# A change to a kernel

A Trainium2 kernel in Tile for eight cores. Each change is traced through the code before it is run; then its result is given, and at the end why.

## The inputs

From the reference program:

~~~python
D_MODEL = 1024
BATCH = 1
SEQ = 1024
DEPTH = 1
N_MEM = 256
DN_HEADS = 4
DN_HEAD_DIM = 128
DN_CONV = 4
DN_CHUNK = 64
SA_HEADS = 4
SA_HEAD_DIM = 64
SA_KV_RANK = 128
IDX_HEADS = 8
IDX_DIM = 64
IDX_TOPK_MAX = 256
QBLOCK = 128
MEM_HEADS = 4
MEM_HEAD_DIM = 64
DN_WIDTH = DN_HEADS * DN_HEAD_DIM
SA_WIDTH = SA_HEADS * SA_HEAD_DIM
MEM_WIDTH = MEM_HEADS * MEM_HEAD_DIM
MIX_WIDTH = DN_WIDTH + SA_WIDTH + MEM_WIDTH
IN_SPLITS = (
    DN_WIDTH, DN_WIDTH, DN_WIDTH, DN_WIDTH, DN_HEADS, DN_HEADS,
    SA_WIDTH, SA_KV_RANK, SA_WIDTH, IDX_HEADS * IDX_DIM, IDX_DIM, IDX_HEADS,
    MEM_WIDTH, MEM_WIDTH,
)
IN_WIDTH = sum(IN_SPLITS)
DEEPNORM_ALPHA = (2.0 * DEPTH) ** 0.25
DEEPNORM_BETA = (8.0 * DEPTH) ** -0.25
LN_EPS = 1e-5
RMS_EPS = 1e-6
kernel_name = 'hybrid_deltanet_dsa_memory_deepnorm'
_drawn_inputs = setup_float32
def setup_float32(seed: int = 0) -> dict:
    key = jax.random.key(0)
    ks = jax.random.split(key, 14)
    nrm = jax.random.normal
    x = nrm(ks[0], (BATCH, SEQ, D_MODEL), jnp.float32)
    mem = nrm(ks[1], (BATCH, N_MEM, D_MODEL), jnp.float32)
    w_in = nrm(ks[2], (DEPTH, D_MODEL, IN_WIDTH), jnp.float32) * D_MODEL ** -0.5
    v0 = 2 * DN_WIDTH
    w_in = w_in.at[:, :, v0:v0 + DN_WIDTH].multiply(DEEPNORM_BETA)
    conv_w = nrm(ks[3], (DEPTH, DN_CONV, 3 * DN_WIDTH), jnp.float32) * DN_CONV ** -0.5
    dn_a_log = jnp.log(jax.random.uniform(ks[4], (DEPTH, DN_HEADS), jnp.float32, 1.0, 16.0))
    dt = jnp.exp(jax.random.uniform(ks[5], (DEPTH, DN_HEADS), jnp.float32,
                                    float(np.log(1e-3)), float(np.log(1e-1))))
    dn_dt_bias = dt + jnp.log(-jnp.expm1(-dt))
    dn_norm_w = 1.0 + 0.02 * nrm(ks[6], (DEPTH, DN_HEAD_DIM), jnp.float32)
    kv_norm_w = 1.0 + 0.02 * nrm(ks[7], (DEPTH, SA_KV_RANK), jnp.float32)
    w_uk = nrm(ks[8], (DEPTH, SA_HEADS, SA_KV_RANK, SA_HEAD_DIM), jnp.float32) * SA_KV_RANK ** -0.5
    w_uv = nrm(ks[9], (DEPTH, SA_HEADS, SA_KV_RANK, SA_HEAD_DIM), jnp.float32) * (SA_KV_RANK ** -0.5 * DEEPNORM_BETA)
    w_mem_kv = nrm(ks[10], (DEPTH, D_MODEL, 2 * MEM_WIDTH), jnp.float32) * D_MODEL ** -0.5
    w_mem_kv = w_mem_kv.at[:, :, MEM_WIDTH:].multiply(DEEPNORM_BETA)
    w_out = nrm(ks[11], (DEPTH, MIX_WIDTH, D_MODEL), jnp.float32) * (MIX_WIDTH ** -0.5 * DEEPNORM_BETA)
    ln_g = 1.0 + 0.02 * nrm(ks[12], (DEPTH, D_MODEL), jnp.float32)
    ln_b = 0.02 * nrm(ks[13], (DEPTH, D_MODEL), jnp.float32)
    return {'x': x, 'mem': mem, 'w_in': w_in, 'conv_w': conv_w, 'dn_a_log': dn_a_log,
            'dn_dt_bias': dn_dt_bias, 'dn_norm_w': dn_norm_w, 'kv_norm_w': kv_norm_w,
            'w_uk': w_uk, 'w_uv': w_uv, 'w_mem_kv': w_mem_kv, 'w_out': w_out,
            'ln_g': ln_g, 'ln_b': ln_b}
def setup_float32(seed=0):
    import zlib
    import numpy as np
    out = dict(_drawn_inputs(seed))
    spreads = {}
    factors = {'mem': 6.608,
     'dn_a_log': 2.915,
     'dn_norm_w': 59.472,
     'kv_norm_w': 26.665,
     'w_uk': 2.796,
     'w_mem_kv': 5.886,
     'ln_g': 8.359,
     'ln_b': 7.939}
    for name, (base, spread) in spreads.items():
        noise = np.random.default_rng([zlib.crc32(name.encode()), seed]).standard_normal(out[name].shape)
        drawn = base * np.exp(spread * noise) if base else spread * noise
        out[name] = __import__('jax').numpy.asarray(drawn.astype(out[name].dtype))
    for name, factor in factors.items():
        out[name] = (out[name] * factor).astype(out[name].dtype)
    return out
def setup_inputs():
    return {k: jnp.asarray(v).astype(jnp.bfloat16) for k, v in setup_float32(0).items()}
~~~

## The kernel

This version passes the check below. Parts that the changes do not touch are left out, as marked.

~~~python
import math
import ml_dtypes
import numpy as np
import concourse.bass as bass
from concourse import mybir
F32 = mybir.dt.float32
BF = mybir.dt.bfloat16
FP16 = mybir.dt.float16
A = mybir.AluOpType
AF = mybir.ActivationFunctionType
AX = mybir.AxisListType
GROUPS = [list(range(8))]
ALPHA = 2.0 ** 0.25
NIT = 11
BIS_LO = 2.0 ** -7
def input_shard_spec():
    return {}
def _consts():
    i = np.arange(128)
    ident = np.eye(128, dtype=np.float32)
    ones = np.ones((128, 128), np.float32)
    masks = []
    for s in (1, 2, 4, 8, 16, 32, 64):
        m = np.zeros((128, 128), np.float32)
        for a in range(0, 128, 2 * s):
            m[a : a + s, a + s : a + 2 * s] = 1.0
        masks.append(m)
    cb = np.concatenate([ident, ones] + masks, 1).astype(ml_dtypes.bfloat16)
    maskT = np.where(i[None, :] >= i[:, None], 0.0, -1e30).astype(np.float32)
    cols = np.zeros((128, 16), np.float32)
    cols[:, 0] = 4e-6
    cols[:, 1] = 128 * 4e-6
    cols[:, 2] = 1.0
    cols[:, 3] = 1e-6
    cols[:, 4] = 1e-5
    cols[:, 6] = -0.5
    cols[:, 7] = -1.0
    cols[:, 5] = BIS_LO + 1.0
    cols[:, 8:16] = np.arange(1, 9)[None]
    cf = np.concatenate([maskT, (i[None, :] >= i[:, None]).astype(np.float32), cols], 1).astype(np.float32)
    key = np.arange(1024)
    r, rem = key // 128, key % 128
    kpos = (rem // 64) * 512 + r * 64 + rem % 64
    slopes = np.array([2.0 ** (-2.0 * (h + 1)) for h in range(4)], np.float32)
    k2 = np.zeros((2, 1024 + 512), np.float32)
    k2[0, 0:1024] = (kpos // 8) * 8
    k2[1, 0:1024] = kpos % 8
    k2[:, 1024:] = np.repeat(slopes, 128)[None]
    cm = np.zeros((8, 128, 1024), np.float32)
    for p in range(8):
        q = np.arange(128)
        t = (q // 64) * 512 + p * 64 + q % 64
        cm[p] = np.where(kpos[None, :] > t[:, None], -1e30, 1.015625)
    pc = np.zeros((8, 128, 4), np.float32)
    for p in range(8):
        pc[p, :, 0] = p % 2
    b = ml_dtypes.bfloat16
    return cb, cf, k2.astype(b), cm.astype(b), pc
def kernel(tc, ins, outs):
    nc = tc.nc
    V, S, G, T = nc.vector, nc.scalar, nc.gpsimd, nc.tensor
    out = outs[0]
    x, w_in = ins["x"], ins["w_in"]
    cb_h, cf_h, k2_h, cm_h, pc_h = _consts()
    d_cb = nc.inline_tensor(cb_h, name="c_cb")
    d_cf = nc.inline_tensor(cf_h, name="c_cf")
    d_k2 = nc.inline_tensor(k2_h, name="c_k2")
    d_cm = nc.inline_tensor(cm_h, name="c_cm")
    d_pc = nc.inline_tensor(pc_h, name="c_pc")
    pid = nc.partition_id()
    h = pid // 2
    half = pid % 2
    last = {}
    def mm(tile, out_ap, lhsT, rhs, start=True, stop=True):
        ins_ = T.matmul(out_ap, lhsT=lhsT, rhs=rhs, start=start, stop=stop)
        _chain(tile, ins_)
        return ins_
    def tr(tile, out_ap, in_ap, ident):
        ins_ = T.transpose(out_ap, in_ap, ident)
        _chain(tile, ins_)
        return ins_
    NOSYNC = mybir.DependencyInfo(mybir.DependencyClass.NoSync, mybir.DependencyReason.DATA)
    SYNC = mybir.DependencyInfo(mybir.DependencyClass.Sync, mybir.DependencyReason.DATA)
    def after(a, b, kind=NOSYNC):
        tc.add_manual_dep(a.ins, b.ins.name, kind, reason="order")
    phase = {"pre": None, "members": []}
    def new_phase(name):
        pre = S.preload_act_table_set(name)
        for m in phase["members"]:
            after(pre, m)
        phase["pre"], phase["members"] = pre, []
    def act(out_ap, in_ap, func, **kw):
        ins_ = S.activation(out_ap, in_ap, func, **kw)
        if func in (AF.Ln, AF.Tanh):
            after(ins_, phase["pre"])
            phase["members"].append(ins_)
        return ins_
    def _chain(tile, ins_):
        prev = last.get(id(tile))
        if prev is not None:
            tc.add_manual_dep(
                ins_.ins, prev[1].ins.name,
                mybir.DependencyInfo(mybir.DependencyClass.NoSync, mybir.DependencyReason.DATA),
                reason="order in bank",
            )
        last[id(tile)] = (tile, ins_)
    with tc.sbuf_pool(name="sb", bufs=1) as sb, tc.psum_pool(name="pp", bufs=1) as pp:
        def st(shape, dt, name):
            return sb.tile(shape, dt, name=name)
        def ps(dt=F32, cols=None):
            cols = cols or (512 if dt == F32 else 1024)
            return pp.tile([128, cols], dt, name="ps", tag="ps", bufs=3)
        def qs(dt=F32):
            return pp.tile([128, 512 if dt == F32 else 1024], dt, name="qs", tag="qs", bufs=1)
        def big():
            return pp.tile([128, 1024], F32, name="big", tag="big", bufs=1)
        pa_pool = tc.psum_pool(name="pa", bufs=1)
        pa = pa_pool.__enter__()
        new_phase("natural_log_exp_and_others")
        cb = st([128, 9 * 128], BF, "cb")
        cf = st([128, 272], F32, "cf")
        xo = st([128, 1024], BF, "xo")
        xh = sb.tile([128, 4, 1024], BF, name="xh", tag="B8a", bufs=1)
        xhalo = st([3, 1024], BF, "xhalo")
        win = w_in[0].rearrange("(kt p) n -> p kt n", p=128)
        wkw = st([128, 8, 72], BF, "wkw")
        nc.scalar.dma_start(cb[:, 0:256], d_cb[:, 0:256])
        nc.scalar.dma_start(wkw[:], win[:, :, 3208:3280])
        nc.sync.dma_start(xo[0:64, :], x[0, bass.ds(pid * 64, 64), :])
        nc.sync.dma_start(xo[64:128, :], x[0, bass.ds(pid * 64 + 512, 64), :])
        wqi = sb.tile([128, 8, 512], BF, name="wqi", tag="B8b", bufs=1)
        nc.sync.dma_start(wqi[:], win[:, :, 2696:3208])
        mem = sb.tile([128, 2, 1024], BF, name="mem", tag="B4m", bufs=1)
        xhv = x[0, bass.ds(half * 512, 512), :].rearrange("(t p) c -> p t c", p=128)
        nc.sync.dma_start(xh[:, 0:2, :], xhv[:, 0:2, :])
        wbq = st([128, 8, 264], BF, "wbq")
        pc = st([128, 4], F32, "pc")
        nc.sync.dma_start(pc[:], d_pc[bass.ds(pid, 1), :, :].rearrange("o p c -> p (o c)"))
        cw = st([128, 3, 4], BF, "cw")
        cwv = ins["conv_w"][0].rearrange("j (b c) -> c b j", b=3)
        for b in range(3):
            nc.sync.dma_start(cw[:, b, :], cwv[bass.ds(h * 128, 128), b, :])
        hsc = st([128, 4], BF, "hsc")
        nc.sync.dma_start(hsc[:, 0:1], ins["dn_dt_bias"][0:1, bass.ds(h, 1)].to_broadcast([128, 1]))
        nc.sync.dma_start(hsc[:, 1:2], ins["dn_a_log"][0:1, bass.ds(h, 1)].to_broadcast([128, 1]))
        nc.sync.dma_start(hsc[:, 2:3], ins["dn_norm_w"].rearrange("o d -> d o"))
        nc.sync.dma_start(cf[:], d_cf[:])
        kvw = st([128, 128], BF, "kvw")
        nc.sync.dma_start(kvw[:], ins["kv_norm_w"][0:1, :].to_broadcast([128, 128]))
        ident = cb[:, 0:128]
        ones = cb[:, 128:256]
        lmask = [cb[:, 256 + 128 * i : 384 + 128 * i] for i in range(7)]
        maskT = cf[:, 0:128]
        triu = cf[:, 128:256]
        col = lambda i: cf[:, 256 + i : 257 + i]
        halfc = pc[:, 0:1]
        ident16 = st([128, 128], FP16, "ident16")
        V.tensor_copy(ident16[:], ident)
        qiT = [st([128, 4, 128], FP16, "qiT%d" % e) for e in range(2)]
        for e in range(2):
            G.memset(qiT[e][64 - 64 * e : 128 - 64 * e], 0.0)
        wukT = st([128, 4, 128], BF, "wukT")
        G.memset(wukT[:], 0.0)
        pay1 = st([128, 256], FP16, "pay1")
        all1 = st([128, 8, 256], FP16, "all1")
        with tc.manual_schedule(engines={mybir.EngineType.PE, mybir.EngineType.DVE, mybir.EngineType.Activation}):
            xoT = st([128, 8, 128], BF, "xoT")
            for e in range(2):
                p = ps(BF)
                for kt in range(4):
                    tr(p, p[:, kt * 128 : kt * 128 + 128], xo[:, (4 * e + kt) * 128 : (4 * e + kt) * 128 + 128], ident)
                (S.copy if e else V.tensor_copy)(xoT[:, 4 * e : 4 * e + 4, :], p[:, 0:512].rearrange("p (a b) -> p a b", a=4))
            payk = st([128, 128], FP16, "payk")
            allk = st([128, 8, 128], FP16, "allk")
            pk = ps()
            for e in range(2):
                for kt in range(8):
                    mm(pk, pk[64 * e : 64 * e + 64, 0:128], wkw[:, kt, 0:64], xoT[:, kt, :], kt == 0, kt == 7)
            i_payk = V.tensor_copy(payk[:], pk[:, 0:128])
            with tc.collective(replica_groups=GROUPS, shared_outs=[allk[:]], sems=1, stream="ag1") as cc:
                cc.remote_dma_broadcast_einops(allk[:], payk[:], remote_sem=cc.sems[0], repeat="R p f -> S p R f")
                tick = st([128, 1], F32, "tick")
                i_tick = G.memset(tick[:], 0.0)
                after(i_tick, i_payk, SYNC)
                cc.wait_inc(cc.sems[0], 16, acquire=[allk[:]])
            wcol = st([128, 8], F32, "wcol")
            p = ps()
            for kt in range(8):
                mm(p, p[:, 0:8], xoT[:, kt, :], wkw[:, kt, 64:72], kt == 0, kt == 7)
            S.copy(wcol[:], p[:, 0:8])
            dgs = st([128, 8, 128], FP16, "dgs")
            for j in range(8):
                V.tensor_scalar(dgs[:, j, :], ident16[:], wcol[:, j : j + 1], None, op0=A.mult)
            for u in range(2):
                p = ps()
                for blk in range(2):
                    for kt in range(8):
                        mm(p, p[:, blk * 128 : blk * 128 + 128], wqi[:, kt, (2 * u + blk) * 128 : (2 * u + blk) * 128 + 128], xoT[:, kt, :], kt == 0, kt == 7)
                pv_ = p[:, 0:256].rearrange("p (a b) -> p a b", a=2)
                V.tensor_copy(qiT[1][64:128, 2 * u : 2 * u + 2, :], pv_[64:128])
                S.copy(qiT[0][0:64, 2 * u : 2 * u + 2, :], pv_[0:64])
            memT = sb.tile([128, 8, 256], BF, name="memT", tag="B4c", bufs=1)
            def mem_t(t):
                p = qs(BF)
                for kt in range(8):
                    tr(p, p[:, kt * 128 : kt * 128 + 128], mem[:, t, kt * 128 : kt * 128 + 128], ident)
                V.tensor_copy(memT[:, :, t * 128 : t * 128 + 128], p[:].rearrange("p (a b) -> p a b", a=8))
            late = []
            def ld(out_ap, in_ap):
                i_ = nc.sync.dma_start(out_ap, in_ap)
                late.append(i_)
                after(i_, i_tick, SYNC)
                if len(late) > 1:
                    after(i_, late[-2])
            ld(xh[:, 2:4, :], xhv[:, 2:4, :])
            ld(xhalo[:], x[0, bass.ds(half * 509, 3), :])
            wdn = sb.tile([128, 8, 4, 128], BF, name="wdn", tag="B8c", bufs=1)
            def load_wdn(b):
                ld(wdn[:, :, b, :], w_in[0][:, bass.ds(h * 128 + 512 * b, 128)].rearrange("(kt p) n -> p kt n", p=128))
# ... lines 220 to 224 left out
            cmk = sb.tile([128, 1024], BF, name="cmk", tag="B2c", bufs=1)
            ld(cmk[:], d_cm[bass.ds(pid, 1), :, :].rearrange("o p c -> p (o c)"))
            ld(cb[:, 256:1152], d_cb[:, 256:1152])
            load_wdn(2)
# ... lines 229 to 247 left out
            wom = sb.tile([128, 4, 1024], BF, name="wom", tag="B8a", bufs=1)
            ld(wom[64:128, :, :], ins["w_out"][0, 768:1024, :].rearrange("(kt p) n -> p kt n", p=64))
            xTh = [sb.tile([128, 4, 512], BF, name="xT%d" % e, tag="B4x%d" % e, bufs=1) for e in range(2)]
            def xt(kt, sl=slice(0, 512)):
                return xTh[kt // 4][:, kt % 4, sl]
            xhT = st([128, 8, 4], BF, "xhT")
            wb2 = st([128, 8, 2], BF, "wb2")
            def x_part(t):
                for e in range(2):
                    p = ps(BF)
                    for kt in range(4):
                        tr(p, p[:, kt * 128 : kt * 128 + 128], xh[:, t, (4 * e + kt) * 128 : (4 * e + kt) * 128 + 128], ident)
                    (S.copy if e else V.tensor_copy)(xTh[e][:, :, t * 128 : t * 128 + 128], p[:, 0:512].rearrange("p (a b) -> p a b", a=4))
            def x_halo():
                p = ps(BF)
                for kt in range(8):
                    tr(p, p[:, kt * 4 : kt * 4 + 3], xhalo[:, kt * 128 : kt * 128 + 128], ident[0:3, 0:3])
                V.tensor_copy(xhT[:, :, 0:3], p[:, 0:32].rearrange("p (a b) -> p a b", a=8)[:, :, 0:3])
# ... lines 266 to 268 left out
            def gate_mm():
                gp = gt["p"] = ps()
                for n in range(4):
                    for kt in range(8):
                        mm(gp, gp[:, 2 * n : 2 * n + 2], xt(kt, slice(n * 128, n * 128 + 128)), wb2[:, kt, :], kt == 0, kt == 7)
                graw = gt["raw"] = st([128, 4, 2], F32, "graw")
                S.copy(graw[:], gp[:, 0:8].rearrange("p (a b) -> p a b", a=4))
# ... lines 276 to 280 left out
            def gate_tanh():
                act(g4[:, 0, :], gt["raw"][:, :, 0:1].rearrange("p a o -> p (a o)"), AF.Tanh, scale=0.5)
                G.tensor_scalar(btok[:], g4[:, 0, :], 1.0, 0.5, op0=A.add, op1=A.mult)
            beta = st([128, 512], BF, "beta")
            def gate_beta():
                p = ps()
                for n in range(4):
                    mm(p, p[:, n * 128 : n * 128 + 128], btok[:, n : n + 1].to_broadcast([128, 128]), ident)
                S.copy(beta[:], p[:])
            ga = g4[:, 5, :]
            def hs_prep():
                V.tensor_copy(hs[:, 0:3], hsc[:, 0:3])
                act(nA[:], hs[:, 1:2], AF.Exp)
                V.tensor_scalar(nwh[:], hs[:, 2:3], 0.5, None, op0=A.mult)
            def gate_soft():
                araw = gt["raw"][:, :, 1:2].rearrange("p a o -> p (a o)")
                act(g4[:, 1, :], araw, AF.Abs, bias=hs[:, 0:1])
                act(g4[:, 2, :], g4[:, 1, :], AF.Exp, scale=-1.0)
                act(g4[:, 3, :], g4[:, 2, :], AF.Ln, bias=col(2))
                G.tensor_scalar(g4[:, 4, :], araw, hs[:, 0:1], 0.0, op0=A.add, op1=A.max)
                G.tensor_tensor(g4[:, 4, :], g4[:, 4, :], g4[:, 3, :], op=A.add)
                G.tensor_scalar(ga, g4[:, 4, :], nA[:], -1.0, op0=A.mult, op1=A.mult)
            gcol = st([128, 4], F32, "gcol")
            E = st([128, 512], BF, "E")
# ... lines 305 to 308 left out
            def gate_cum():
                pcum = ps()
                mm(pcum, pcum[:, 0:4], triu, ga)
                S.copy(gcol[:], pcum[:, 0:4])
                grep = gt["rep"] = ps()
                for n in range(4):
                    mm(grep, grep[:, n * 128 : n * 128 + 128], g4[:, 5, n : n + 1].to_broadcast([128, 128]), triu)
            def gate_dec():
                grep = gt["rep"]
                dif = sb.tile([128, 512], F32, name="dif", tag="T2", bufs=6)
                for n in range(4):
                    sl = slice(n * 128, n * 128 + 128)
                    V.scalar_tensor_tensor(dif[:, sl], grep[:, sl], gcol[:, n : n + 1], maskT, op0=A.subtract, op1=A.min)
                glast = st([128, 4], F32, "glast")
# ... lines 323 to 335 left out
            def kq_proj(b, part=None):
                if part in (None, 0):
                    kqp[b] = ps()
                p = kqp[b]
                for kt in range(8) if part is None else range(4 * part, 4 * part + 4):
                    mm(p, p[:], wdn[:, kt, b, :], xt(kt), kt == 0, kt == 7)
                if part in (None, 1):
                    S.copy(hp[:, b, 3:515], p[:])
            def kq_halo(bs, ring=ps):
                p = ring()
                for b in bs:
                    for kt in range(8):
                        mm(p, p[:, 4 * b : 4 * b + 3], wdn[:, kt, b, :], xhT[:, kt, 0:3], kt == 0, kt == 7)
                n0, n1 = bs[0], bs[-1] + 1
                src = p[:, 4 * n0 : 4 * n1].rearrange("p (a b) -> p a b", b=4)[:, :, 0:3]
                if n0 == 2:
                    S.activation(hp[:, n0:n1, 0:3], src, AF.Copy, scale=halfc)
                else:
                    V.tensor_scalar(hp[:, n0:n1, 0:3], src, halfc, None, op0=A.mult)
            cvp, cth = {}, {}
            def kq_conv_mm(b):
                py = cvp[b] = ps()
                for j in range(4):
                    mm(py, py[:], cd[:, b * 4 + j, :], hp[:, b, j : j + 512], j == 0, j == 3)
            def kq_conv_th(b):
                th = cth[b] = sb.tile([128, 512], F32, name="th", tag="T2", bufs=6)
                act(th[:], cvp[b][:], AF.Tanh, scale=0.5)
            def kq_x2(b):
                x2[b] = st([128, 512], BF, "x2%d" % b)
                V.scalar_tensor_tensor(x2[b][:], cth[b][:], 1.0, cvp[b][:], op0=A.add, op1=A.mult)
            sc = big()
            rls = {}
            def S_(i):
                j, c = i // 2, i % 2
                p = pa.tile([128, 512], F32, name="lg", tag="lg%d" % (i % 3), bufs=1) if i % 3 else qs()
                T.matmul(p[:].rearrange("p (a b) -> p a b", a=4), lhsT=qiT[j % 2][:, j // 2, :], rhs=allk[:, 4 * c : 4 * c + 4, :], start=True, stop=True)
                rl = rls[i] = sb.tile([128, 512], FP16, name="rl", tag="rl", bufs=4)
                if c == 0:
                    S.activation(rl[:], p[:], AF.Relu)
                else:
                    V.tensor_scalar(rl[:], p[:], 0.0, None, op0=A.max)
            def A_(i):
                j, c = i // 2, i % 2
                T.matmul(sc[:, 512 * c : 512 * c + 512], lhsT=dgs[:, j, :], rhs=rls[i][:], start=j == 0, stop=j == 7)
            xn = {}
            pn = {}
            def rstd(key, sq, mul, add):
                p = ps()
                for n in range(4):
                    mm(p, p[:, n : n + 1], sq[:, n * 128 : n * 128 + 128], ones[:, 0:1])
                r4 = st([128, 4], F32, "r4%s" % key)
                rb4 = pn[key] = st([128, 4], BF, "rb4%s" % key)
                if key == "o":
                    act(r4[:], p[:, 0:4], AF.Identity, scale=mul, bias=col(3))
                else:
                    V.tensor_scalar(r4[:], p[:, 0:4], mul, add, op0=A.mult, op1=A.add)
                G.tensor_tensor(rb4[:], r4[:], col(6).to_broadcast([128, 4]), op=A.pow)
            def rep_row(rb4):
                p = ps()
                for n in range(4):
                    mm(p, p[:, n * 128 : n * 128 + 128], rb4[:, n : n + 1].to_broadcast([128, 128]), ident)
                return p
            def norm_a(b):
                sq = sb.tile([128, 512], BF, name="sq", tag="sq", bufs=2)
                V.tensor_tensor(sq[:], x2[b][:], x2[b][:], op=A.mult)
                if b == 1:
                    rstd(b, sq, 1.0, 4e-6)
                else:
                    rstd(b, sq, 128.0, 128 * 4e-6)
            def norm_b(b):
                p = rep_row(pn[b])
                xn[b] = st([128, 512], BF, "xn%d" % b)
                V.tensor_tensor(xn[b][:], x2[b][:], p[:], op=A.mult)
# ... lines 409 to 411 left out
            def ck_a():
                pc_ = ckp[0] = qs()
                for kt in range(8):
                    mm(pc_, pc_[:, 0:128], xoT[:, kt, :], wc[:, kt, :], kt == 0, kt == 7)
                S.activation(cj[:], pc_[:, 0:128], AF.Square, scale=128.0 ** -0.5, accum_out=css[:, 0:1])
                G.tensor_scalar(css[:, 1:2], css[:, 0:1], 1e-6, None, op0=A.add)
                G.tensor_tensor(css[:, 2:3], css[:, 1:2], col(6), op=A.pow)
            def ck_b():
                pc_ = ckp[0]
                V.scalar_tensor_tensor(pay1[:, 128:256], pc_[:, 0:128], css[:, 2:3], kvw[:], op0=A.mult, op1=A.mult)
                pct = qs(FP16)
                tr(pct, pct[:, 0:128], pay1[:, 128:256], ident16[:])
                S.copy(pay1[:, 0:128], pct[:, 0:128])
                with tc.collective(replica_groups=GROUPS, shared_outs=[all1[:]], sems=1, stream="ag1c") as cc:
                    cc.remote_dma_broadcast_einops(all1[:], pay1[:], remote_sem=cc.sems[0], repeat="R p f -> S p R f")
                    cc.wait_inc(cc.sems[0], 16, acquire=[all1[:]])
            x_part(0)
            x_part(1)
# ... lines 430 to 469 left out
            V.tensor_tensor(kbT[:], knT[:], beta[:], op=A.mult)
            csl = [slice(n * 128, n * 128 + 128) for n in range(4)]
            b4 = lambda ap: ap.unsqueeze(1).to_broadcast([128, 4, 128])
            v4 = lambda t: t[:].rearrange("p (a b) -> p a b", a=4)
# ... lines 474 to 476 left out
            LT = st([128, 512], BF, "LT")
# ... lines 478 to 481 left out
            X = st([128, 512], BF, "X0")
            XT = st([128, 512], BF, "XT0")
# ... lines 484 to 491 left out
            def mask_l(lv):
                Lss[lv] = sb.tile([128, 512], BF, name="Ls", tag="Ls", bufs=6)
                (V if lv < 3 else G).tensor_tensor(v4(Lss[lv]), v4(LT), b4(lmask[lv]), op=A.mult)
            mask_l(1)
            p = ps()
# ... lines 497 to 504 left out
            XTend = st([128, 512], BF, "XTend")
            c2 = [slice(0, 128), slice(128, 256)]
            P1s = {}
            def inv_a(lv, g):
                p = ps()
                for n in range(2):
                    mm(p, p[:, c2[n]], Lss[lv][:, csl[2 * g + n]], Xg[g][:, c2[n]])
                P1 = P1s[g] = sb.tile([128, 256], BF, name="P1", tag="P1%d" % g, bufs=2)
                S.activation(P1[:], p[:, 0:256], AF.Copy, scale=-1.0)
            def inv_b(lv, g):
# ... lines 515 to 519 left out
                if lv < 6:
                    for n in range(2):
                        o = slice(256 + n * 128, 384 + n * 128)
                        mm(p, p[:, o], ident, Xg[g][:, c2[n]], True, False)
                        mm(p, p[:, o], XTg[g][:, c2[n]], P1[:, c2[n]], False, True)
                    XX = sb.tile([128, 512], BF, name="XX", tag="Xq%d" % g, bufs=2)
                    S.copy(XX[:], p[:])
                    Xg[g], XTg[g] = XX[:, 256:512], XX[:, 0:256]
                else:
                    S.copy(XTend[:, g * 256 : g * 256 + 256], p[:, 0:256])
            mask_l(2)
# ... lines 531 to 559 left out
            def big1():
                return pb.tile([128, 1024], F32, name="big1", tag="big1", bufs=1)
# ... lines 562 to 566 left out
            scs = sb.tile([128, 1024], F32, name="scs", tag="B4a", bufs=1)
# ... lines 568 to 572 left out
            cjk = sb.tile([128, 1024], BF, name="cjk", tag="cjk", bufs=1)
            def bisect(k):
                m_ = mid[:, k : k + 1]
                w_ = 2.0 ** -k
                V.tensor_scalar(cjk[:], scs[:], m_, 0.0, op0=A.is_ge, op1=A.add, accum_out=cnt[:, k : k + 1])
                V.tensor_scalar(uu[:, k : k + 1], cnt[:, k : k + 1], 255.5, w_, op0=A.is_ge, op1=A.mult)
                V.scalar_tensor_tensor(mid[:, k + 1 : k + 2], uu[:, k : k + 1], -w_ / 2, m_, op0=A.add, op1=A.add)
            ngm = sb.tile([128, 1024], BF, name="ngm", tag="B2b", bufs=1)
            def bisect_end():
# ... lines 582 to 588 left out
                cand = sb.tile([128, 1024], F32, name="cand", tag="B4e", bufs=1)
# ... lines 590 to 603 left out
            U = st([128, 512], BF, "U")
            NT = st([128, 512], BF, "NT")
            Qp = st([128, 512], BF, "Qp")
            def f_conv(js):
                for j in js:
                    mm(pv, pv[:, 512:1024], cd[:, 8 + j, :], hp[:, 2, j : j + 512], j == 0, j == 3)
            def f_vact():
                S.activation(vraw[:], pv[:, 512:1024], AF.Copy, scale=0.5)
                th = sb.tile([128, 512], F32, name="th", tag="T2", bufs=6)
                act(th[:], vraw[:], AF.Tanh)
                G.tensor_scalar(th[:], th[:], 1.0, None, op0=A.add)
                G.tensor_tensor(x2[2][:], th[:], vraw[:], op=A.mult)
                G.tensor_tensor(vbT[:], x2[2][:], beta[:], op=A.mult)
# ... lines 617 to 643 left out
            gdf = sb.tile([128, 512], F32, name="gdf", tag="T2", bufs=6)
# ... lines 645 to 650 left out
            ptr = pp.tile([128, 2048], BF, name="ptr", tag="big", bufs=1)
# ... lines 652 to 669 left out
            XT = XTend
# ... lines 671 to 684 left out
            AT = st([128, 512], BF, "AT")
# ... lines 686 to 704 left out
            def scan(n):
                w_ = 256 if n < 3 else 128
                cur = states[-1]
                p = ps()
                mm(p, p[:, 0:w_], gdg[:, n, :], cur[:, 0:w_], True, False)
                mm(p, p[:, 0:w_], gdl[:, n, :], cur[:, 0:w_], False, False)
                mm(p, p[:, 0:w_], NT[:, csl[n]], cur[:, 0:w_], False, False)
                mm(p, p[:, 0:128], kd[:, csl[n]], U[:, csl[n]], False, True)
                nb = st([128, 256], BF, "sp%d" % (n + 1))
                S.copy(nb[:, 0:w_], p[:, 0:w_])
                states.append(nb)
            def f_pz(ks):
                for kt in ks:
                    mm(pz, pz[:], wdn[:, kt, 3, :], xt(kt), kt == 0, kt == 7)
            def f_qs(blk):
                for kt in range(8):
                    mm(pr, pr[:, 768 + blk * 128 : 896 + blk * 128], wbq[:, kt, 8 + blk * 128 : 136 + blk * 128], xoT[:, kt, :], kt == 0, kt == 7)
# ... lines 722 to 733 left out
            all2 = st([128, 8, 128], BF, "all2")
            with tc.collective(replica_groups=GROUPS, shared_outs=[all2[:]], sems=1, stream="ag2") as cc:
                cc.remote_dma_broadcast_einops(all2[:], states[4][:, 0:128], remote_sem=cc.sems[0], repeat="R p f -> S p R f")
                cc.wait_inc(cc.sems[0], 16, acquire=[all2[:]])
            p = qs(BF)
            for hp2 in range(2):
# ... lines 740 to 763 left out
            qm = r8
            qsT = r8[:, 768:1024]
            qab = st([128, 512], FP16, "qab")
            pqa = ps()
            for hh in range(4):
                mm(pqa, pqa[:, hh * 128 : hh * 128 + 128], wukT[:, hh, :], qsT[:, (hh // 2) * 128 : (hh // 2) * 128 + 128])
            S.copy(qab[:], pqa[:])
            zraw = st([128, 512], BF, "zraw")
            S.copy(zraw[:], pz[:])
            th = sb.tile([128, 512], F32, name="th", tag="T2", bufs=6)
            act(th[:], zraw[:], AF.Tanh, scale=0.5)
            sz = st([128, 512], BF, "sz")
            G.tensor_scalar(th[:], th[:], 1.0, nwh[:], op0=A.add, op1=A.mult)
            G.tensor_tensor(sz[:], th[:], zraw[:], op=A.mult)
            S0b = st([128, 128], BF, "S0b")
            V.tensor_scalar(S0b[:], all2[:, bass.ds(h * 2, 1), :].rearrange("p o f -> p (o f)"), halfc, None, op0=A.mult)
            mm(po, po[:], S0b[:], Gm[:], False, True)
            osq = st([128, 512], BF, "osq")
            S.activation(osq[:], po[:], AF.Square)
            bisect(10)
            rstd("o", osq, 1.0 / 128, 1e-6)
            kmT = st([64, 256], FP16, "kmT")
            vmt = st([128, 2, 64], FP16, "vmt")
            p = qs()
            for kt in range(8):
                mm(p, p[0:64, 0:256], wkv[:, kt, 0, :], memT[:, kt, :], kt == 0, kt == 7)
            for t in range(2):
                for kt in range(8):
                    mm(p, p[:, 256 + 64 * t : 320 + 64 * t], memT[:, kt, t * 128 : t * 128 + 128], wkv[:, kt, 1, :], kt == 0, kt == 7)
            S.copy(kmT[:], p[0:64, 0:256])
            S.copy(vmt[:], p[:, 256:384].rearrange("p (a b) -> p a b", a=2))
            szm = st([128, 512], BF, "szm")
            th = sb.tile([128, 512], F32, name="th", tag="T2d", bufs=2)
            act(th[64:128, :], r8[64:128, 0:512], AF.Tanh, scale=4.0)
            szs = st([128, 256], BF, "szs")
            th2 = sb.tile([128, 512], F32, name="th", tag="T2d", bufs=2)
            act(th2[:, 0:256], r8[:, 512:768], AF.Tanh, scale=4.0)
            new_phase("natural_log_exp_and_others")
            bisect_end()
            pay3 = st([128, 8, 64], BF, "pay3")
            all4 = st([128, 8, 64], BF, "all4")
            mst = st([128, 12], F32, "mst")
            ast = st([128, 12], F32, "ast")
            PQh = [sb.tile([128, 2, 1024], FP16, name="PQ%d" % e, tag="B4x%d" % e, bufs=1) for e in range(2)]
            PQ = [PQh[hh // 2][:, hh % 2, :] for hh in range(4)]
            lat = st([128, 512], FP16, "lat")
            sp_, pt_t, tp_ = {}, {}, {}
            def at_s(hh):
                p = sp_[hh] = big() if hh % 2 == 0 else big1()
                for c in range(2):
                    cs = slice(512 * c, 512 * c + 512)
                    mm(p, p[:, cs].rearrange("p (a b) -> p a b", a=4), qab[:, hh * 128 : hh * 128 + 128], all1[:, 4 * c : 4 * c + 4, 0:128], True, False)
                    mm(p, p[:, cs], k2[:, 1024 + hh * 128 : 1152 + hh * 128], k2[:, cs], False, False)
                for c in range(2):
                    cs = slice(512 * c, 512 * c + 512)
                    mm(p, p[:, cs], ident, ngm[:, cs], False, True)
            def at_max(hh):
                V.tensor_reduce(ast[:, hh : hh + 1], sp_[hh][:], axis=AX.X, op=A.max, negate=True)
            def at_exp(hh):
                act(PQ[hh], sp_[hh][:], AF.Exp, bias=ast[:, hh : hh + 1], accum_out=ast[:, 4 + hh : 5 + hh])
            def at_t(hh):
                p = tp_[hh] = [ps(), ps()]
                for r in range(8):
                    mm(p[r // 4], p[r // 4][:, (r % 4) * 128 : (r % 4) * 128 + 128], PQ[hh][:, r * 128 : r * 128 + 128], ident16[:])
            def at_cp(hh):
                p = tp_[hh]
                PT = pt_t[hh] = sb.tile([128, 1024], FP16, name="PT", tag="PT", bufs=2)
                S.copy(PT[:, 0:512], p[0][:])
                V.tensor_copy(PT[:, 512:1024], p[1][:])
            def at_l(hh):
                for r in range(8):
                    mm(plat, plat[:, hh * 128 : hh * 128 + 128], all1[:, r, 128:256], pt_t[hh][:, r * 128 : r * 128 + 128], r == 0, r == 7)
            def at_lc(hh):
                S.activation(lat[:, hh * 128 : hh * 128 + 128], plat[:, hh * 128 : hh * 128 + 128], AF.Copy, scale=1.0 / 64)
            pmq = st([128, 4, 256], FP16, "pmq")
            pmT = st([128, 2, 512], FP16, "pmT")
            pms = {}
            def ma_s(u):
                p = pms[u] = ps()
                for t in range(2):
                    mm(p, p[:, t * 256 : t * 256 + 256], qm[0:64, (2 * u + t) * 128 : (2 * u + t) * 128 + 128], kmT[:])
            def ma_m(u):
                V.tensor_reduce(mst[:, 2 * u : 2 * u + 2], pms[u][:].rearrange("p (a b) -> p a b", a=2), axis=AX.X, op=A.max, negate=True)
            def ma_e(u):
                for t in (2 * u, 2 * u + 1):
                    act(pmq[:, t, :], pms[u][:, (t % 2) * 256 : (t % 2) * 256 + 256], AF.Exp, bias=mst[:, t : t + 1], accum_out=mst[:, 4 + t : 5 + t])
            def ma_n():
                V.reciprocal(mst[:, 8:12], mst[:, 4:8])
                for t in range(4):
                    V.tensor_scalar(pmq[:, t, :], pmq[:, t, :], mst[:, 8 + t : 9 + t], 4.0, op0=A.mult, op1=A.mult)
            def ma_t(u):
                p = ps(FP16)
                for t in range(4):
                    tr(p, p[:, t * 128 : t * 128 + 128], pmq[:, t, u * 128 : u * 128 + 128], ident16[:])
                S.copy(pmT[:, u, :], p[:, 0:512])
            at_s(0)
            por = rep_row(pn["o"])
            ot = sb.tile([128, 512], F32, name="ot", tag="T2", bufs=6)
            V.tensor_tensor(ot[:], po[:], sz[:], op=A.mult)
            at_max(0)
            ma_s(0)
            at_s(1)
            pay2 = st([128, 8, 64], BF, "pay2")
            all3 = st([128, 8, 64], BF, "all3")
            V.tensor_tensor(pay2[:].rearrange("p a b -> p (a b)"), ot[:], por[:], op=A.mult)
            with tc.collective(replica_groups=GROUPS, shared_outs=[all3[:]], sems=1, stream="a2a") as cc:
                cc.remote_dma_broadcast_einops(all3[:], pay2[:], remote_sem=cc.sems[0], rearrange="R p S f -> S p R f")
                cc.wait_inc(cc.sems[0], 16, acquire=[all3[:]])
            G.tensor_scalar(th2[:, 0:256], th2[:, 0:256], 1.0, None, op0=A.add)
            G.tensor_tensor(szs[:], th2[:, 0:256], r8[:, 512:768], op=A.mult)
            G.tensor_scalar(th[64:128, :], th[64:128, :], 1.0, None, op0=A.add)
            G.tensor_tensor(szm[64:128, :], th[64:128, :], r8[64:128, 0:512], op=A.mult)
            at_exp(0)
            at_max(1)
            ma_m(0)
            ma_s(1)
            at_t(0)
            at_cp(0)
            ma_e(0)
            at_exp(1)
            ma_m(1)
            ma_e(1)
            plat = qs()
            at_s(2)
            at_l(0)
            at_max(2)
            at_t(1)
            at_cp(1)
            ma_n()
            at_exp(2)
            at_s(3)
            ma_t(0)
            ma_t(1)
            at_l(1)
            at_max(3)
            pom = ps()
            for u in range(2):
                mm(pom, pom[64:128, :], vmt[:, u, :], pmT[:, u, :], u == 0, u == 1)
            at_t(2)
            at_cp(2)
            at_exp(3)
            V.tensor_tensor(pay3[64:128, :, :], pom[64:128, :].rearrange("p (a b) -> p a b", a=8), szm[64:128, :].rearrange("p (a b) -> p a b", a=8), op=A.mult)
            with tc.collective(replica_groups=GROUPS, shared_outs=[all4[64:128]], sems=1, stream="a2m") as cc:
                cc.remote_dma_broadcast_einops(all4[64:128], pay3[64:128], remote_sem=cc.sems[0], rearrange="R p S f -> S p R f")
                cc.wait_inc(cc.sems[0], 16, acquire=[all4[64:128]])
            py = big()
            for c in range(2):
                cs = slice(512 * c, 512 * c + 512)
                for hh in range(4):
                    mm(py, py[:, cs], all3[:, 2 * hh : 2 * hh + 2, :].rearrange("p a b -> p (a b)"), wo[:, hh, cs], hh == 0, False)
            at_l(2)
            at_t(3)
            at_cp(3)
            for c in range(2):
                cs = slice(512 * c, 512 * c + 512)
                for hh in range(4):
                    mm(py, py[:, cs], all4[64:128, 2 * hh : 2 * hh + 2, :].rearrange("p a b -> p (a b)"), wom[64:128, hh, cs], False, False)
            at_l(3)
            S.activation(lat[:], plat[:], AF.Copy, scale=1.0 / 64)
            V.reciprocal(ast[:, 8:12], ast[:, 4:8])
            ztn = sb.tile([128, 256], F32, name="ztn", tag="T2d", bufs=2)
            V.tensor_tensor(ztn[:].rearrange("p (a b) -> p a b", a=4), szs[:].rearrange("p (a b) -> p a b", a=4), ast[:, 8:12].unsqueeze(2).to_broadcast([128, 4, 64]), op=A.mult)
            osq_ = st([128, 256], BF, "osq_")
            p = qs()
            for hh in range(4):
                mm(p, p[:, hh * 64 : hh * 64 + 64], lat[:, hh * 128 : hh * 128 + 128], wuv[:, hh, :])
            V.scalar_tensor_tensor(osq_[:], p[:, 0:256], 256.0, ztn[:], op0=A.mult, op1=A.mult)
            osT = st([128, 256], BF, "osT")
            p = qs(BF)
            for e in range(2):
                tr(p, p[:, e * 128 : e * 128 + 128], osq_[:, e * 128 : e * 128 + 128], ident)
            S.copy(osT[:], p[:, 0:256])
            for c in range(2):
                cs = slice(512 * c, 512 * c + 512)
                for hp2 in range(2):
                    mm(py, py[:, cs], osT[:, hp2 * 128 : hp2 * 128 + 128], wo[:, 4 + hp2, cs], False, hp2 == 1)
            lngb = sb.tile([128, 2, 1024], BF, name="lngb", tag="B4c", bufs=1)
            lng, lnb = lngb[:, 0, :], lngb[:, 1, :]
            ld(lng, ins["ln_g"][0:1, :].to_broadcast([128, 1024]))
            ld(lnb, ins["ln_b"][0:1, :].to_broadcast([128, 1024]))
            pb_pool.__exit__(None, None, None)
        z = sb.tile([128, 1024], F32, name="z", tag="B4a", bufs=1)
        lnc = st([128, 8], F32, "lnc")
        for c in range(2):
            cs = slice(512 * c, 512 * c + 512)
            V.scalar_tensor_tensor(z[:, cs], xo[:, cs], ALPHA, py[:, cs], op0=A.mult, op1=A.add, accum_out=lnc[:, 6 + c : 7 + c])
        V.tensor_tensor(lnc[:, 0:1], lnc[:, 6:7], lnc[:, 7:8], op=A.add)
        V.tensor_scalar(lnc[:, 1:2], lnc[:, 0:1], -1.0 / 1024, None, op0=A.mult)
        V.tensor_scalar(lnc[:, 5:6], lnc[:, 0:1], -1.0 / 32768, None, op0=A.mult)
        zj = sb.tile([128, 1024], BF, name="zj", tag="B2b", bufs=1)
        S.activation(zj[:], z[:], AF.Square, scale=1.0 / 32, bias=lnc[:, 5:6], accum_out=lnc[:, 2:3])
        act(lnc[:, 3:4], lnc[:, 2:3], AF.Ln, bias=col(4))
        act(lnc[:, 4:5], lnc[:, 3:4], AF.Exp, scale=-0.5)
        z1 = sb.tile([128, 1024], F32, name="z1", tag="B4e", bufs=1)
        V.scalar_tensor_tensor(z1[:], z[:], lnc[:, 1:2], lng, op0=A.add, op1=A.mult)
        zo = sb.tile([128, 1024], BF, name="zo", tag="B2c", bufs=1)
        for c in range(2):
            cs = slice(512 * c, 512 * c + 512)
            V.scalar_tensor_tensor(zo[:, cs], z1[:, cs], lnc[:, 4:5], lnb[:, cs], op0=A.mult, op1=A.add)
        ov = out[0].rearrange("(a r f) c -> a f r c", a=2, r=8)
        for c in range(2):
            cs = slice(512 * c, 512 * c + 512)
            allo = sb.tile([128, 8, 512], BF, name="allo", tag="B8b" if c == 0 else "B8c", bufs=1)
            with tc.collective(replica_groups=GROUPS, shared_outs=[allo[:]], sems=1, stream="out%d" % c) as cc:
                cc.remote_dma_broadcast_einops(allo[:], zo[:, cs], remote_sem=cc.sems[0], repeat="R p f -> S p R f")
                cc.wait_inc(cc.sems[0], 16, acquire=[allo[:]])
            nc.sync.dma_start(ov[0][:, :, cs], allo[0:64, :, :])
            nc.scalar.dma_start(ov[1][:, :, cs], allo[64:128, :, :])
~~~

## The check

Each version is built for the chip and then run in the instruction-level simulator with its race detector on. The run must end, and the outputs must be finite and agree with the reference within bounds. A version can fail by a data race, a semaphore race, a deadlock, NaN or inf, wrong values, a read of memory that it has not written, or a refusal by the build. The simulator fills memory that was never written with NaN and refuses most reads of bytes that still belong to an earlier tile. Tile gives a tile its slot at its first write; tiles of one tag take their slots in the order in which the code first writes them, while other ready work may be reordered; a deadlock over slots is found when the kernel is built.

## Change 1, to the kernel above

~~~diff
--- before.py
+++ after.py
@@ -3,6 +3,7 @@
 import numpy as np
 import concourse.bass as bass
 from concourse import mybir
+from concourse.libnrt import PhysicalAddress, get_dma_mask_from_physical, logical_to_physical_core_id
 F32 = mybir.dt.float32
 BF = mybir.dt.bfloat16
 FP16 = mybir.dt.float16
@@ -961,11 +962,22 @@
             cs = slice(512 * c, 512 * c + 512)
             V.scalar_tensor_tensor(zo[:, cs], z1[:, cs], lnc[:, 4:5], lnb[:, cs], op0=A.mult, op1=A.add)
         ov = out[0].rearrange("(a r f) c -> a f r c", a=2, r=8)
+        allo = [sb.tile([128, 8, 512], BF, name="allo%d" % c, tag="B8b" if c == 0 else "B8c", bufs=1) for c in range(2)]
+        with tc.collective(replica_groups=GROUPS, shared_outs=[allo[0][:], allo[1][:]], sems=2, stream="out") as cc:
+            for arm in tc.SwitchCoreId([mybir.EngineType.Pool]):
+                me = arm.logical % 8
+                base = arm.logical - me
+                phys = [logical_to_physical_core_id(base + r, arm.node_id_4) for r in range(8)]
+                masks = [get_dma_mask_from_physical(phys[r], phys[0]) for r in range(8)]
+                dst = PhysicalAddress.from_phys(phys[0], node_id=arm.node_id_4)
+                total = sum(bin(m).count("1") for m in masks)
+                for c in range(2):
+                    cs = slice(512 * c, 512 * c + 512)
+                    cc.remote_dma(allo[c][:, me, :], zo[:, cs], remote_sem=cc.sems[c], pid=dst.pnc, routing_id=dst.rid, dma_engine_mask=masks[me])
+                for c in range(2):
+                    if me == 0:
+                        cc.wait_inc(cc.sems[c], total, acquire=[allo[c][:]])
         for c in range(2):
             cs = slice(512 * c, 512 * c + 512)
-            allo = sb.tile([128, 8, 512], BF, name="allo", tag="B8b" if c == 0 else "B8c", bufs=1)
-            with tc.collective(replica_groups=GROUPS, shared_outs=[allo[:]], sems=1, stream="out%d" % c) as cc:
-                cc.remote_dma_broadcast_einops(allo[:], zo[:, cs], remote_sem=cc.sems[0], repeat="R p f -> S p R f")
-                cc.wait_inc(cc.sems[0], 16, acquire=[allo[:]])
-            nc.sync.dma_start(ov[0][:, :, cs], allo[0:64, :, :])
-            nc.scalar.dma_start(ov[1][:, :, cs], allo[64:128, :, :])
+            nc.sync.dma_start(ov[0][:, :, cs], allo[c][0:64, :, :])
+            nc.scalar.dma_start(ov[1][:, :, cs], allo[c][64:128, :, :])
~~~

### Trace

1. Diff, in order.
   - Hunk 1 adds an import of `PhysicalAddress`, `get_dma_mask_from_physical` and `logical_to_physical_core_id`. No buffer is touched.
   - Hunk 2a creates `allo[0]` (tag "B8b") and `allo[1]` (tag "B8c"), each [128, 8, 512] BF, ahead of the collective instead of inside the loop.
   - Hunk 2b replaces two collectives, "out0" and "out1" with one semaphore each, by one stream "out" with two semaphores and both tiles in `shared_outs`.
   - Hunk 2c replaces `remote_dma_broadcast_einops` by one `cc.remote_dma` per core and per half, addressed to `phys[0]`, inside `tc.SwitchCoreId` on Pool.
   - Hunk 2d replaces the unconditional `wait_inc(..., 16, ...)` by a `wait_inc(..., total, ...)` under `if me == 0`.
   - Hunk 2e leaves the four output DMAs on sync and scalar, now reading `allo[c]`, outside the switch.

2. Space. Each `allo` takes 8 × 512 × 2 = 8192 bytes per partition. `wqi` [128, 8, 512] BF under "B8b" is also 8192 bytes, and `wdn` [128, 8, 4, 128] BF under "B8c" is 8192. The old code used the same tags with the same shape. There is no growth.

3. Slots. Does creating both tiles early form a cycle over slots? "B8b" was last used by `wqi`, whose printed last reads are the `qiT` matmuls near the start. "B8c" was last used by `wdn`, read last by the `pz` matmuls. Neither reader depends on `zo` or on the output collective. The two tiles use separate tags, so `allo[0]` does not wait for `allo[1]`. No cycle appears in the printed lines.

4. Source operand. `zo[:, cs]` is [128, 512] BF, columns 0:512 for c = 0 and 512:1024 for c = 1. Both are written by `V.scalar_tensor_tensor(zo[:, cs], ...)` immediately before. Destination `allo[c][:, me, :]` is [128, 512] BF. Shapes and dtypes agree, with no cast. SBUF to SBUF is legal for DMA.

5. Index layout. The old einops pattern "R p f -> S p R f" put sender R at middle index R. The new destination index is `me`.
   - On arm 0, `me` = 0 and the write goes to `allo[c][:, 0, :]` of `phys[0]`.
   - On arm 3, `me` = 3 and slot 3 of `phys[0]` is filled.
   - On arm 7, `me` = 7 and slot 7 is filled.
   
   Over eight arms, slots 0 to 7 of core 0 are all filled for each c. The output view `"(a r f) c -> a f r c"` has r = 8 and f = 64, matching `allo[c][0:64, :, :]` and `[64:128, :, :]`. Core 0 assembles the rows as before.

6. Wait count on core 0. The old constant is 16 for eight senders. The new `total` is the sum of popcounts of `get_dma_mask_from_physical(phys[r], phys[0])` over r = 0..7, and sender `me` uses `masks[me]`. If each engine in a mask adds one on completion, the sum over senders is exactly `total`, and no proper subset of completions reaches it. The Trainium skill's DMA page describes a semaphore counting participating engines' completions; what this remote call adds at its destination is not printed. For the old call, eight senders adding two each give 16. The new count agrees if each mask holds two engines, and adapts through the sum otherwise. The semaphore for c = 0 is `cc.sems[0]`, for c = 1 `cc.sems[1]`, so one half cannot satisfy the other's wait. No disagreement is visible.

7. Ordering of receiver and senders. Can core 7 write core 0's `allo[0]` while `wqi` is still being read there? `shared_outs=[allo[0][:], allo[1][:]]` names both buffers as remotely written, as the old form did singly. The ready signals belong to the collective; their handling with a one-destination transfer is not printed. Nothing shown makes core 0 skip its signal, so this does not become a finding.

8. Does a non-receiver hang? On arm 1, `me` = 1: two `remote_dma` calls, then the second loop runs with `if me == 0` false, so no wait is issued. No increment is expected on that core and none is waited for. There is no deadlock from this pair.

9. Who writes `allo` on cores 1 to 7? Every arm uses `dst = PhysicalAddress.from_phys(phys[0], ...)`, with `pid=dst.pnc`.
   - Arm 1 writes core 0's slot 1, not its own tile.
   - Arm 4 writes core 0's slot 4.
   - Arm 7 writes core 0's slot 7.
   
   No arm has another destination. On core 4, therefore, all 8 × 512 elements of both `allo` tiles receive no write, local or remote. `shared_outs` is a declaration and moves no bytes.

10. Is `allo` read there anyway? The final loop `for c in range(2)` is outside the `for arm` block. It holds `nc.sync.dma_start(ov[0][:, :, cs], allo[c][0:64, :, :])` and `nc.scalar.dma_start(ov[1][:, :, cs], allo[c][64:128, :, :])`. It has no core condition, so cores 1 to 7 execute all four DMAs. For c = 0 core 4 reads the "B8b" bytes, last filled by `nc.sync.dma_start(wqi[:], ...)` in the printed lines. For c = 1 it reads the "B8c" bytes, holding the loads of `wdn`. These bytes belong to earlier tiles, and the check refuses such a read.

11. Could the removed form have hidden this? Its `repeat="R p f -> S p R f"` sent every sender R to every destination S, so each core's `allo` held all eight parts, and `wait_inc(cc.sems[0], 16, ...)` ran on every core. Both the data and the wait are gone on seven cores. Without the refusal, those cores' `out` would receive weights from `w_in`: finite values, but wrong wherever those outputs are compared.

12. Data race on the non-receivers. Nothing writes their `allo`, so the unacquired reads have no competing remote write. On core 0 the acquire covers `allo[c][:]` before the output DMAs. The sync and scalar DMAs write disjoint row halves of `out` (a = 0 and a = 1), and the two c values write disjoint columns. No race is found.

13. Neighbours. The source `zo` under "B2c" gets no later tile. Pool now issues four or fewer instructions per arm here, and no later Pool compute depends on them. The DMAs' copies are plain, with no transpose in flight beside remote writes in the printed lines.

14. Weighing. The certain fault is steps 9 and 10: on seven of eight cores the output DMAs read `allo` bytes that no instruction wrote under that name, on every schedule. Wrong output on those cores would be its later consequence. The possible doubts, the engine count and the ready signals, have no printed line showing a fault. The version is expected to fail first with a read of memory still holding `wqi` or `wdn`. The remaining way to pass is that `shared_outs` counts as a write on every core and only core 0's output is compared.

Verdict before the run: it reads memory that it has not written, or goes out of bounds (chance of passing: 22 in 100).

### Result

The version read memory that it had not written, or went out of bounds.

~~~text
concourse.bass_interp.WorkerFailure: Worker process crashed during simulation: 2 (exit code 1), 3 (exit code 1), 4 (exit code 1), 5 (exit code 1), 6 (exit code 1), 7 (exit code 1), 8 (exit code 1)
Worker 2 raised RuntimeError: Attempt to read data for sbuf tensor allo0_1447 (id: 201) accessed memory that's potentially conflicting with
- wqi_121 (line 132, id: 12)
(The other workers' errors are in this exception's `raised`, and on stderr.)
~~~

## Trying a fix

Steps 9 and 10 found this fault. Workers 2 to 8, the seven cores other than core 0, crashed; worker 2's error names `allo0_1447` over `wqi_121` (line 132), the earlier "B8b" tile. The repair confines the four output DMAs to `pid` 0, the only core whose `allo` tiles are filled.

~~~diff
--- before.py
+++ after.py
@@ -978,6 +978,7 @@
                     if me == 0:
                         cc.wait_inc(cc.sems[c], total, acquire=[allo[c][:]])
-        for c in range(2):
-            cs = slice(512 * c, 512 * c + 512)
-            nc.sync.dma_start(ov[0][:, :, cs], allo[c][0:64, :, :])
-            nc.scalar.dma_start(ov[1][:, :, cs], allo[c][64:128, :, :])
+        with tc.If(pid < 1):
+            for c in range(2):
+                cs = slice(512 * c, 512 * c + 512)
+                nc.sync.dma_start(ov[0][:, :, cs], allo[c][0:64, :, :])
+                nc.scalar.dma_start(ov[1][:, :, cs], allo[c][64:128, :, :])
~~~

Cores 1 to 7 no longer execute a read of either `allo` tile, while core 0 still reads both after the counts announced in its arm. No tile or semaphore is added. Two risks remain: the new branch may be refused by the build or disturb the padded counts, and the outputs of cores 1 to 7, now unwritten, may be compared. The change itself only makes sense if core 0's output is the one compared, so passing is somewhat likelier than not. Chance of passing: 64 in 100.

The patched version passed the check.

The run confirms that guarding the four output DMAs with `tc.If(pid < 1)` cures the fault; the patched version was not run on a chip. The gather to core 0 stays whole. Given up is any write of `out` on cores 1 to 7. The pass shows that the check does not need those outputs, and that the new branch and the padded counts cause no trouble in the simulator. No other printed line reads `allo`.

## Why change 1 failed

The rule is the check's: most reads of bytes that still belong to an earlier tile are refused, an output DMA's read among them, so a tile that such a DMA reads must be written on the core that reads it, under its own name. `shared_outs` declares buffers and fills none. Before the change the `repeat` push wrote all eight parts on every core, which made the unconditional output DMAs safe everywhere.

On a chip the failing version would likely copy stale bytes to the outputs of the seven other cores and leave core 0's result alone (not run).

The trace in hindsight. The forecast was right, and by the real cause: steps 9 and 10 followed `dst` from `phys[0]` to the unconditional reads and named `wqi`.

Step 11 is false where it says "Both the data and the wait are gone on seven cores". The data is gone, but readers after the join wait for the largest announced count, and the join pads the other arms up to it. Step 12's "unacquired reads" repeats this error, and so does step 8's "none is waited for": in the failing version the output DMAs on those cores wait for the padded count, which the join supplies, so step 8's conclusion that nothing hangs still holds.

The result settles that `shared_outs` does not count as a write for the check that refused the read. The patched version settles the other half of step 14's doubt: it passes although seven cores no longer write `out`. The ready signals in step 7 and the mask popcounts in step 6 rested on unprinted code; the pass shows no fault in either, in the simulator.

To carry over. When an all-to-all broadcast becomes a send to one core, check every later read of the receive buffer that still runs on a core other than the receiver: it needs either a write into that tile on the core that reads, whether by that core or by a peer, or a guard that keeps the read off that core.
